# A change to a kernel

A Trainium2 kernel in Tile. Each change is traced through the code before it is run; then its result is given, and at the end why.

## The reference

~~~python
import jax, jax.numpy as jnp
from jax import lax
import numpy as np
D_MODEL = 1024
BATCH = 1
SEQ = 4096
DEPTH = 1
HEAD_DIM = 64
SB_HEADS = 8
SW_HEADS = 8
SW_KV_HEADS = 2
SB_WIDTH = SB_HEADS * HEAD_DIM
SW_WIDTH = SW_HEADS * HEAD_DIM
SW_KV_WIDTH = SW_KV_HEADS * HEAD_DIM
MIX_WIDTH = SB_WIDTH + SW_WIDTH
WINDOW = 128
BLOCK = 128
RMS_EPS = 1e-6
NEG_INF = -1e30
IN_SPLIT_SIZES = (SB_WIDTH, SB_WIDTH, SB_WIDTH, SB_WIDTH, SW_WIDTH, SW_KV_WIDTH, SW_KV_WIDTH, SW_WIDTH)
IN_WIDTH = 4 * SB_WIDTH + 2 * SW_WIDTH + 2 * SW_KV_WIDTH
kernel_name = "hymba_stickbreak_swa_sink_adaln"
def rmsnorm(x, g):
    xf = x.astype(jnp.float32)
    y = xf * lax.rsqrt(jnp.mean(xf * xf, axis=-1, keepdims=True) + RMS_EPS)
    return (y * g.astype(jnp.float32)).astype(x.dtype)
def alibi_slopes(n):
    return jnp.asarray([2.0 ** (-8.0 * (h + 1) / n) for h in range(n)], dtype=jnp.float32)
def stick_breaking_attention(q, k, v):
    S, Dh = q.shape[1], q.shape[3]
    scale = Dh ** -0.5
    outs = []
    for start in range(0, S, BLOCK):
        end = start + BLOCK
        qb = q[:, start:end]
        kb = k[:, :end]
        vb = v[:, :end]
        z = jnp.einsum('bqhd,bkhd->bhqk', qb, kb).astype(jnp.float32) * scale
        qpos = start + jnp.arange(BLOCK)[:, None]
        kpos = jnp.arange(end)[None, :]
        causal = kpos < qpos
        log_beta = jax.nn.log_sigmoid(z)
        log_1mb = jnp.where(causal, jax.nn.log_sigmoid(-z), 0.0)
        later = lax.cumsum(log_1mb, axis=3, reverse=True) - log_1mb
        w = jnp.where(causal, jnp.exp(log_beta + later), 0.0)
        outs.append(jnp.einsum('bhqk,bkhd->bqhd', w.astype(v.dtype), vb))
    return jnp.concatenate(outs, axis=1)
def sliding_window_sink_attention(q, k, v, sinks, slopes):
    B, S, H, Dh = q.shape
    Hkv = k.shape[2]
    G = H // Hkv
    nb = S // BLOCK
    qb = q.reshape(B, nb, BLOCK, Hkv, G, Dh)
    def band(t):
        tb = t.reshape(B, nb, BLOCK, Hkv, Dh)
        prev = jnp.pad(tb[:, :-1], ((0, 0), (1, 0), (0, 0), (0, 0), (0, 0)))
        return jnp.concatenate([prev, tb], axis=2)
    kb, vb = band(k), band(v)
    s = jnp.einsum('bnqhgd,bnshd->bhgnqs', qb, kb).astype(jnp.float32) * (Dh ** -0.5)
    r = jnp.arange(BLOCK)[:, None]
    j = jnp.arange(2 * BLOCK)[None, :]
    rel = (BLOCK + r - j)
    kpos = (jnp.arange(nb)[:, None, None] - 1) * BLOCK + j[None]
    valid = (rel >= 0)[None] & (rel < WINDOW)[None] & (kpos >= 0)
    m = slopes.reshape(Hkv, G)[:, :, None, None, None]
    logits = s - m * rel.astype(jnp.float32)
    logits = jnp.where(valid, logits, NEG_INF)
    sink = jnp.broadcast_to(sinks.astype(jnp.float32).reshape(1, Hkv, G, 1, 1, 1),
                            logits.shape[:-1] + (1,))
    p = jax.nn.softmax(jnp.concatenate([logits, sink], axis=-1), axis=-1)[..., :-1]
    o = jnp.einsum('bhgnqs,bnshd->bnqhgd', p.astype(v.dtype), vb)
    return o.reshape(B, S, H, Dh)
def setup_inputs(seed: int = 0) -> dict:
    key = jax.random.key(seed)
    ks = jax.random.split(key, 11)
    D = D_MODEL
    x = jax.random.normal(ks[0], (BATCH, SEQ, D), jnp.float32)
    c = jax.random.normal(ks[1], (BATCH, D), jnp.float32)
    w_ada = jax.random.normal(ks[2], (DEPTH, D, 3 * D), jnp.float32) * (0.5 * D ** -0.5)
    b_ada = jax.random.normal(ks[3], (DEPTH, 3 * D), jnp.float32) * 0.01
    norm_g = 1.0 + 0.01 * jax.random.normal(ks[4], (DEPTH, D), jnp.float32)
    w_in = jax.random.normal(ks[5], (DEPTH, D, IN_WIDTH), jnp.float32) * (D ** -0.5)
    sinks = jax.random.normal(ks[6], (DEPTH, SW_HEADS), jnp.float32) * 0.5
    w_out = jax.random.normal(ks[7], (DEPTH, MIX_WIDTH, D), jnp.float32) * (MIX_WIDTH ** -0.5)
    final_g = 1.0 + 0.01 * jax.random.normal(ks[8], (D,), jnp.float32)
    return {"x": x, "c": c, "w_ada": w_ada, "b_ada": b_ada, "norm_g": norm_g,
            "w_in": w_in, "sinks": sinks, "w_out": w_out, "final_g": final_g}
def reference(x, c, w_ada, b_ada, norm_g, w_in, sinks, w_out, final_g):
    B, S, _ = x.shape
    slopes = alibi_slopes(SW_HEADS)
    offsets = np.cumsum(IN_SPLIT_SIZES)[:-1].tolist()
    cond = jax.nn.silu(c)
    for l in range(DEPTH):
        mod = cond @ w_ada[l] + b_ada[l]
        shift, scale, gate = jnp.split(mod, 3, axis=-1)
        h = rmsnorm(x, norm_g[l]) * (1.0 + scale[:, None, :]) + shift[:, None, :]
        proj = h @ w_in[l]
        sb_q, sb_k, sb_v, sb_g, sw_q, sw_k, sw_v, sw_g = jnp.split(proj, offsets, axis=-1)
        y_sb = stick_breaking_attention(
            sb_q.reshape(B, S, SB_HEADS, HEAD_DIM),
            sb_k.reshape(B, S, SB_HEADS, HEAD_DIM),
            sb_v.reshape(B, S, SB_HEADS, HEAD_DIM)).reshape(B, S, SB_WIDTH)
        y_sb = y_sb * jax.nn.silu(sb_g)
        y_sw = sliding_window_sink_attention(
            sw_q.reshape(B, S, SW_HEADS, HEAD_DIM),
            sw_k.reshape(B, S, SW_KV_HEADS, HEAD_DIM),
            sw_v.reshape(B, S, SW_KV_HEADS, HEAD_DIM),
            sinks[l], slopes).reshape(B, S, SW_WIDTH)
        y_sw = y_sw * jax.nn.silu(sw_g)
        y = jnp.concatenate([y_sb, y_sw], axis=-1) @ w_out[l]
        x = x + gate[:, None, :] * y
    return rmsnorm(x, final_g)
_drawn_inputs = setup_inputs
def setup_inputs(seed=0):
    import zlib
    import numpy as np
    out = dict(_drawn_inputs(seed))
    spreads = {}
    factors = {'b_ada': 8.0, 'norm_g': 8.0, 'sinks': 200.0, 'final_g': 200.0}
    for name, (base, spread) in spreads.items():
        noise = np.random.default_rng([zlib.crc32(name.encode()), seed]).standard_normal(out[name].shape)
        drawn = base * np.exp(spread * noise) if base else spread * noise
        out[name] = __import__('jax').numpy.asarray(drawn.astype(out[name].dtype))
    for name, factor in factors.items():
        out[name] = (out[name] * factor).astype(out[name].dtype)
    return out
~~~

## The kernel

This version passes the check below. Parts that the changes do not touch are left out, as marked.

~~~python
from contextlib import ExitStack
import concourse.bass as bass
import concourse.tile as tile
from concourse import mybir
from concourse._compat import with_exitstack
F32 = mybir.dt.float32
F16 = mybir.dt.float16
BF16 = mybir.dt.bfloat16
I32 = mybir.dt.int32
AF = mybir.ActivationFunctionType
ALU = mybir.AluOpType
PSUM = bass.MemoryType.PSUM
DRAM = bass.MemoryType.DRAM
D = 1024
KD = D // 128
NCH = 26
SBQ, SBK, SBV, SBG, SWQ, SWK, SWV, SWG = 0, 4, 8, 12, 16, 20, 21, 22
T = 512
NB = T // 128
EPS = 1e-6
HS = 16.0
WS = 1024.0
PROJ = 1.0 / (HS * WS)
YS = 1.0 / 16.0
# ... lines 25 to 30 stand in the diff
        self.tc, self.nc = tc, tc.nc
        self.x, self.c, self.w_ada, self.b_ada, self.norm_g = x[0], c, w_ada[0], b_ada, norm_g
# ... lines 33 to 39 stand in the diff
        self.const = p
        d = ctx.enter_context(tc.tile_pool(name="dram", bufs=1, space=DRAM))
        self.wsc = [d.tile([128, KD, 2, 128], F16, name=f"wsc{i}") for i in range(NCH)]
        self.ident = p.tile([128, 128], F32, name="ident")
        self.wo = p.tile([128, KD, 2, D], F16, name="wo")
# ... lines 45 to 50 stand in the diff
        self.sink = p.tile([128, 8], F32, name="sink")
        self.nsink = p.tile([128, 8], F32, name="nsink")
        self.mh = p.tile([128, 1], F32, name="mh")
        self.alive = p.tile([128, 4], F32, name="alive")
    def open_work(self, ctx, sfx, bufs):
        self.P = {}
        for nm, n in bufs.items():
            kw = dict(space=PSUM) if nm in ("mm", "z", "pv") else {}
            self.P[nm] = ctx.enter_context(self.tc.tile_pool(name=nm + sfx, bufs=n, **kw))
    def f32t(self):
        return self.P["f"].tile([128, D], F32, tag="f", name="f")
    def mm(self):
        return self.P["mm"].tile([128, 512], F32, tag="mm", name="mm")
    def setup_small(self):
        nc = self.nc
        P = self.P
        rows = P["f"].tile([40, 128], F32, tag="f", name="rows")
        nc.sync.dma_start(out=rows[0:8, :], in_=self.c.rearrange("o (k p) -> (o k) p", p=128))
        nc.sync.dma_start(out=rows[8:16, :], in_=self.norm_g.rearrange("o (k p) -> (o k) p", p=128))
        nc.sync.dma_start(out=rows[16:40, :], in_=self.b_ada.rearrange("o (k p) -> (o k) p", p=128))
        nc.gpsimd.memset(self.ident, 0.0)
# ... lines 72 to 77 stand in the diff
        col = self.const.tile([128, 40], F32, name="col")
        nc.vector.tensor_copy(col, ps[:, 0:40])
        cond = self.const.tile([128, KD], F32, name="cond")
# ... lines 81 to 133 stand in the diff
        nc.vector.tensor_scalar(out=self.nsink, in0=self.sink, scalar1=-1.0, scalar2=None, op0=ALU.mult)
        rel = self.P["y32"].tile([128, 256], F32, tag="y32", name="rel")
        nc.gpsimd.iota(rel, pattern=[[-1, 256]], base=128, channel_multiplier=1,
                       allow_small_or_imprecise_dtypes=True)
        nc.vector.tensor_scalar(out=self.bias, in0=rel, scalar1=-1.0, scalar2=None, op0=ALU.mult)
        nc.gpsimd.affine_select(out=self.bias, in_=self.bias, pattern=[[-1, 256]], compare_op=ALU.is_ge,
                                fill=NEG, base=128, channel_multiplier=1)
        nc.gpsimd.affine_select(out=self.bias, in_=self.bias, pattern=[[1, 256]], compare_op=ALU.is_ge,
                                fill=NEG, base=-1, channel_multiplier=-1)
        nc.gpsimd.memset(self.d1, 1.0)
        nc.gpsimd.affine_select(out=self.d1, in_=self.d1, pattern=[[0, 4], [1, 256]], compare_op=ALU.is_ge,
                                fill=0.0, base=-128, channel_multiplier=-1)
# ... lines 146 to 208 stand in the diff
        nc.gpsimd.tensor_scalar(out=r, in0=ssq, scalar1=1.0 / D, scalar2=EPS, op0=ALU.mult, op1=ALU.add)
        nc.gpsimd.tensor_tensor(out=r, in0=r, in1=self.mh, op=ALU.pow)
        return r
    def x_load(self, src):
# ... lines 213 to 215 left out
    def ssq(self, xt):
        junk = self.P["h32"].tile([128, D], BF16, tag="h32", name="junk")
        ssq = self.P["sm"].tile([128, 1], F32, tag="ssq", name="ssq")
        self.nc.scalar.activation(junk, xt, AF.Square, accum_out=ssq)
        return self.rinv(ssq)
    def x_norm(self, xt):
        r = self.ssq(xt)
        self.nc.vector.tensor_scalar(out=xt, in0=xt, scalar1=r, scalar2=None, op0=ALU.mult)
    def x_items(self, s, row0):
# ... lines 225 to 238 stand in the diff
                for i in range(2):
                    kk = k + j
                    nc.tensor.transpose(ps[:, j * 256 + i * 128: j * 256 + (i + 1) * 128],
                                        st[2 * g + i][:, kk * 128:(kk + 1) * 128], self.ident)
            h = self.P["h32"].tile([128, 2, 256], F32, tag="h32", name="h32")
            for j in range(2):
                kk = k + j
                nc.scalar.activation(h[:, j, :], ps[:, j * 256:(j + 1) * 256], AF.Identity,
                                     bias=self.s16[:, kk:kk + 1], scale=self.a16[:, kk:kk + 1])
            cols = slice(g * 256, (g + 1) * 256)
            nc.vector.tensor_copy(hT[:, k:k + 2, 0, cols], h)
            nc.gpsimd.tensor_tensor(out=hT[:, k:k + 2, 1, cols], in0=h, in1=hT[:, k:k + 2, 0, cols], op=ALU.subtract)
        out = []
        for g in range(2):
            out.append(([(0.0, lambda g=g: load(g))], [(0.0, lambda g=g: norm(g))],
                        [(440.0, lambda g=g, k=k: tr(g, k)) for k in range(0, KD, 2)]))
        return out
    def chunk_items(self, s, c, evac):
        nc = self.nc
        st = {}
        items = []
# ... lines 260 to 266 stand in the diff
                    nc.tensor.matmul(out=ps, lhsT=w[:, k, a, :], rhs=hT[:, k, b, :],
                                     start=(k == 0 and i == 0), stop=(k == KD - 1 and i == 2))
            if k0 == KD - 2:
                evac(ps)
                del self.wq[(s, c)]
        for k0 in range(0, KD, 2):
            items.append((1300.0, lambda k0=k0: part(k0)))
        return items
    def split_heads(self, ps, dst, scale=(PROJ, PROJ)):
        nc = self.nc
        a, b = scale
        nc.scalar.activation(dst[0:64, 0], ps[0:64], AF.Copy, scale=a)
        nc.scalar.activation(dst[64:128, 1], ps[64:128], AF.Copy, scale=b)
        nc.vector.scalar_tensor_tensor(out=dst[64:128, 0], in0=ps[0:64], scalar=a, in1=dst[0:64, 0],
                                       op0=ALU.mult, op1=ALU.subtract)
        nc.vector.scalar_tensor_tensor(out=dst[0:64, 1], in0=ps[64:128], scalar=b, in1=dst[64:128, 1],
                                       op0=ALU.mult, op1=ALU.subtract)
    def evac_q(self, s, pair):
        def f(ps):
            nc = self.nc
            t = self.P["q"].tile([128, 2, 2, T], F16, tag="q", name="q")
# ... lines 288 to 293 left out
    def evac_k(self, s, pair, pool):
        def f(ps):
            t = self.P[pool].tile([128, 2, T], F16, tag=pool, name=pool)
# ... lines 297 to 299 left out
    def evac_g(self, s, pair):
        def f(ps):
            nc = self.nc
            t = self.P["gs"].tile([128, T], F32, tag="gs", name="gs")
# ... lines 304 to 307 left out
    def v_items(self, s, blk0):
        nc = self.nc
        st = {}
# ... lines 311 to 319 left out
        def part(tb, k0):
            if k0 == 0:
                st["ps"] = self.mm()
            hT, ps = self.hT[s], st["ps"]
# ... lines 324 to 329 left out
        def shared(tb):
            hT = self.hT[s]
# ... lines 332 to 344 left out
        items.append([(1350.0, lambda tb=tb: shared(tb)) for tb in range(NB)])
        return items
    def att_s1(self, s, pair, g, st):
        nc = self.nc
        P = self.P
# ... lines 350 to 352 left out
        kp = self.kp[4 if sw else pair]
# ... lines 354 to 373 left out
        if not sw:
            nb = P["nb"].tile([128, 4, 256], F32, tag="nb", name="nb")
            be = P["beta"].tile([128, 4, 256], F32, tag="beta", name="beta")
# ... lines 377 to 382 left out
            nc.vector.tensor_tensor_scan(out=nbf, data0=nbf, data1=d1, initial=1.0, op0=ALU.mult, op1=ALU.max)
            if self.general:
                nc.vector.tensor_copy(self.carry[:, 2 * g:2 * g + 2, 2 * pair:2 * pair + 2].rearrange("p i h -> p h i"),
                                      nb[:, :, 0].rearrange("p (h i) -> p h i", i=2))
            elif s * NB + 2 * g >= 2:
                nc.vector.tensor_tensor(out=self.alive, in0=self.alive, in1=nb[:, :, 0], op=ALU.max)
            nc.vector.tensor_tensor(out=be[:, :, 0:255], in0=be[:, :, 0:255], in1=nb[:, :, 1:256], op=ALU.mult)
            w = be
        else:
            sp = P["nb"].tile([128, 4, 256], F32, tag="nb", name="sp")
            p = P["beta"].tile([128, 4, 256], F32, tag="beta", name="p")
            nm = P["sm"].tile([128, 4], F32, tag="nm", name="nm")
            sm = P["sm"].tile([128, 4], F32, tag="smm", name="smm")
            es = P["sm"].tile([128, 4], F32, tag="es", name="es")
            h0 = (pair - 4) * 2
            first = (s == 0 and g == 0 and not self.general)
            for u in range(4):
                h = h0 + u // 2
                c0 = 128 if (first and u % 2 == 0) else 0
                bias = self.bias0 if (self.general and g == 0 and u % 2 == 0) else self.bias
                nc.vector.tensor_tensor_reduce(out=sp[:, u, c0:256], in0=z[:, u, c0:256], in1=bias[:, c0:256],
                                               scale=-2.0 ** -(h + 1), scalar=self.nsink[:, h:h + 1], op0=ALU.add, op1=ALU.min,
                                               accum_out=nm[:, u:u + 1])
            for u in range(4):
                c0 = 128 if (first and u % 2 == 0) else 0
                if c0:
                    nc.gpsimd.memset(p[:, u, 0:128], 0.0)
                nc.scalar.activation(p[:, u, c0:256], sp[:, u, c0:256], AF.Exp, scale=-1.0, bias=nm[:, u:u + 1],
                                     accum_out=sm[:, u:u + 1])
            sk = self.sink[:, h0:h0 + 2].unsqueeze(2).to_broadcast([128, 2, 2])
            nc.vector.tensor_tensor(out=es.rearrange("p (a b) -> p a b", b=2), in0=nm.rearrange("p (a b) -> p a b", b=2),
                                    in1=sk, op=ALU.add)
            nc.scalar.activation(es, es, AF.Exp)
            nc.vector.tensor_tensor(out=sm, in0=sm, in1=es, op=ALU.add)
            nc.vector.reciprocal(sm, sm)
            for u in range(4):
# ... lines 419 to 427 stand in the diff
    def att_s2(self, st):
        wT = st["wT"] = self.P["wT"].tile([128, 2, KD, 128], F16, tag="wT", name="wT")
        for e in range(2):
            self.nc.sync.dma_start_transpose(out=wT[:, e], in_=st["w"][:, e, :])
    def att_s3(self, s, pair, g, st, blk0):
        nc = self.nc
        sw = pair >= 4
        wT = st["wT"].rearrange("p e (h c) n -> p e h (c n)", h=2)
        pv = self.P["pv"].tile([128, 256], F32, tag="pv", name="pv")
        b = blk0 + 2 * g
        for n, (vb, c0, c1, o0) in enumerate(((b, 128, 384, 0), (b - 1, 0, 128, 0), (b + 1, 384, 512, 128))):
            v = self.v[vb]
            for i, (a, e) in enumerate(PASSES):
                for h in range(2):
                    vc = 512 + (pair - 4) // 2 * 64 if sw else pair * 128 + h * 64
                    nc.tensor.matmul(out=pv[h * 64:(h + 1) * 64, o0:o0 + c1 - c0], lhsT=v[:, a, vc:vc + 64],
                                     rhs=wT[:, e, h, c0:c1], start=(n == 0 and i == 0), stop=(n == 2 and i == 2),
                                     skip_group_check=True)
        cols = slice(g * 256, (g + 1) * 256)
        if self.general and not sw:
            nc.vector.tensor_copy(self.acc[:, pair, cols], pv)
            return
        self.gate(s, pair, g, pv)
    def gate(self, s, pair, g, pv):
        nc = self.nc
        if g == 0:
            self.yT[(s, pair)] = self.P["yT"].tile([128, 2, T], F16, tag="yT", name="yT")
        y = self.yT[(s, pair)]
        cols = slice(g * 256, (g + 1) * 256)
        y32 = self.P["y32"].tile([128, 256], F32, tag="y32", name="y32")
        nc.vector.tensor_tensor(out=y32, in0=pv, in1=self.g[(s, pair)][:, cols], op=ALU.mult)
        nc.vector.tensor_copy(y[:, 0, cols], y32)
        nc.gpsimd.tensor_tensor(out=y[:, 1, cols], in0=y32, in1=y[:, 0, cols], op=ALU.subtract)
    def o_items(self, s, tb, row0):
        nc = self.nc
        st = {}
        items = []
        rows = bass.ds(row0 + tb * 128, 128)
        def part(n, m0):
# ... lines 467 to 469 left out
            if m0 == 0:
                st["ps"] = self.mm()
            ps = st["ps"]
            for m in range(m0, m0 + 2):
                y = self.yT[(s, m)]
                for i, (a, b) in enumerate(PASSES):
                    nc.tensor.matmul(out=ps, lhsT=y[:, a, tb * 128:(tb + 1) * 128],
                                     rhs=self.wo[:, m, b, n * 512:(n + 1) * 512],
                                     start=(m == 0 and i == 0), stop=(m == 7 and i == 2))
            if m0 == 6:
                xt = st["x"]
                sl = slice(n * 512, (n + 1) * 512)
                nc.vector.scalar_tensor_tensor(out=xt[:, sl], in0=ps, scalar=OUTS, in1=xt[:, sl],
                                               op0=ALU.mult, op1=ALU.add)
                if n == 1:
                    r = self.ssq(xt)
                    nc.vector.scalar_tensor_tensor(out=xt, in0=xt, scalar=r, in1=self.fg, op0=ALU.mult, op1=ALU.mult)
                    nc.sync.dma_start(out=self.out[rows, :], in_=xt)
        for n in range(2):
# ... lines 489 to 499 stand in the diff
        self.hT, self.q, self.k, self.g, self.v, self.yT, self.wq = {}, {}, {}, {}, {}, {}, {}
        self.kp = [self.P["kp"].tile([128, 2, 128], F16, name=f"kp{i}") for i in range(5)]
# ... lines 502 to 508 stand in the diff
        self.setup_masks()
        for i in range(5):
            nc.gpsimd.memset(self.kp[i], 0.0)
        v0 = self.P["v"].tile([128, 2, 640], F16, tag="v", name="v")
# ... lines 513 to 525 stand in the diff
        last_group = {}
        for s in range(NS):
# ... lines 528 to 536 stand in the diff
            vo = [0, 1, 4, 2, 3]
            for i in vo[:nv]:
                add(vi[i])
            for p in range(1, 4):
                add(self.chunk_items(s, SWQ + p, self.evac_q(s, 4 + p)))
                pair_groups(s, 4 + p)
                if s > 0:
                    add(self.o_items(s - 1, p - 1, (s - 1) * T), last_group[s - 1])
                elif p < 3:
# ... lines 546 to 552 stand in the diff
                          self.chunk_items(s, SBQ + p, self.evac_q(s, p)),
                          self.chunk_items(s, SBG + p, self.evac_g(s, p))]
# ... lines 555 to 600 stand in the diff
        t = 0
        for i, (ns, f, after) in enumerate(fill):
            while done_s3[0] < after or (t < nt and due[t] <= start[i] and ready(t, i)):
                run_tick(t)
                t += 1
            f()
        while t < nt:
            run_tick(t)
            t += 1
    def reach_flag(self):
        nc = self.nc
        m = self.P["sm"].tile([128, 1], F32, tag="ssq", name="am")
        nc.vector.tensor_reduce(out=m, in_=self.alive, op=ALU.max, axis=mybir.AxisListType.X)
        ps = self.mm()
        nc.tensor.transpose(ps[0:1, 0:128], m, self.ident)
# ... lines 616 to 618 left out
    def older(self, qb, idx):
        nc = self.nc
        P = self.P
        kt = P["kv"].tile([128, 8, 128], F16, tag="ko", name="ko")
        vt = P["kv"].tile([128, 2, 512], F16, tag="vo", name="vo")
# ... lines 624 to 626 left out
        for h in range(8):
            for j in range(2):
                nc.tensor.matmul(out=z[:, h, :], lhsT=self.q[("G", h // 2)][:, j, h % 2, qb * 128:(qb + 1) * 128],
                                 rhs=kt[:, h, :], start=(j == 0), stop=(j == 1))
        st = {"w": P["w16"].tile([128, 2, D], F16, tag="w16", name="w16o")}
        for e in range(2):
            nb = P["nb"].tile([128, 4, 129], F32, tag="nb", name="nbo")
            be = P["beta"].tile([128, 4, 128], F32, tag="beta", name="beo")
# ... lines 635 to 639 left out
            nc.vector.memset(nb, 0.0)
            nc.scalar.activation(nb[:, :, 0:128], zz, AF.Sigmoid, scale=-0.125)
            nc.scalar.activation(be, zz, AF.Sigmoid, scale=0.125)
            nbf = nb.rearrange("p u n -> p (u n)")[:, ::-1]
            d1f = d1.rearrange("p u n -> p (u n)")[:, ::-1]
            nc.vector.tensor_tensor_scan(out=nbf, data0=nbf, data1=d1f, initial=1.0, op0=ALU.mult, op1=ALU.max)
            nc.vector.tensor_copy(cr, nb[:, :, 0])
            nc.vector.tensor_tensor(out=be, in0=be, in1=nb[:, :, 1:129], op=ALU.mult)
            w, t = be.rearrange("p u n -> p (u n)"), st["w"][:, :, 512 * e:512 * e + 512]
            nc.scalar.activation(t[:, 0], w, AF.Copy, scale=WS)
            nc.vector.scalar_tensor_tensor(out=t[:, 1], in0=w, scalar=WS, in1=t[:, 0], op0=ALU.mult, op1=ALU.subtract)
        self.att_s2(st)
        wT = st["wT"]
        pv = P["pv"].tile([128, 4, 128], F32, tag="pv", name="pvo")
        for p in range(4):
            for i, (a, b) in enumerate(PASSES):
                for h in range(2):
                    c = (2 * p + h) * 64
                    nc.tensor.matmul(out=pv[h * 64:(h + 1) * 64, p, :], lhsT=vt[:, a, c:c + 64],
                                     rhs=wT[:, b, 2 * p + h, :], start=(i == 0), stop=(i == 2), skip_group_check=True)
        acc = self.acc[:, :, qb * 128:(qb + 1) * 128]
        nc.vector.tensor_tensor(out=acc, in0=pv, in1=acc, op=ALU.add)
# ... lines 662 to 668 stand in the diff
        nblk = NS * NB + 3
        self.kd = dp.tile([nblk, 128, 8, 128], F16, name="kd")
        self.vd = dp.tile([nblk, 128, 2, 512], F16, name="vd")
        gp = self.P["gp"]
        self.acc = gp.tile([128, 4, T], F32, name="acc")
        self.carry = gp.tile([128, NB, 8], F32, name="carry")
        self.bias0 = gp.tile([128, 256], BF16, name="bias0")
        vprev = gp.tile([128, 2, 640], F16, name="vprev")
        self.kp = [self.P["kp"].tile([128, 2, 128], F16, name=f"kpg{i}") for i in range(5)]
        for t in self.kp + [vprev]:
            nc.vector.memset(t, 0.0)
        nc.vector.tensor_copy(self.bias0, self.bias)
        nc.vector.memset(self.bias0[:, 0:128], NEG)
        zero = self.P["f"].tile([128, 1024], F16, tag="f", name="zero")
# ... lines 683 to 685 left out
            nc.sync.dma_start(out=self.vd[i], in_=zero.rearrange("p (j n) -> p j n", n=512))
        def run(items):
            for _, f in items:
# ... lines 689 to 695 stand in the diff
                run(self.chunk_items("G", c, evac))
            def attend(pair):
# ... lines 698 to 703 stand in the diff
                for it in g:
                    run(it)
            self.v[-1] = vprev
            for it in self.v_items("G", 0):
                run(it)
            for tb in range(NB):
                nc.sync.dma_start(out=self.vd[bass.ds(s * NB + (tb + 3), 1)].rearrange("o p j n -> (o p) j n"),
                                  in_=self.v[tb][:, :, 0:512])
            chunk(SWK, self.evac_k("G", 4, "ksw"))
            for p in range(4):
                chunk(SWQ + p, self.evac_q("G", 4 + p))
                chunk(SWG + p, self.evac_g("G", 4 + p))
                attend(4 + p)
            for p in range(4):
                chunk(SBK + p, self.evac_k("G", p, "ksb"))
                kt = self.k[("G", p)]
                for tb in range(NB):
                    nc.sync.dma_start(
                        out=self.kd[bass.ds(s * NB + (tb + 3), 1), :, 2 * p:2 * p + 2, :].rearrange(
                            "o p h n -> (o p) h n"),
                        in_=kt[:, :, tb * 128:(tb + 1) * 128])
                chunk(SBQ + p, self.evac_q("G", p))
                chunk(SBG + p, self.evac_g("G", p))
                attend(p)
            with tc.For_i(0, s * NB + 2, 1) as jj:
                for qb in range(NB):
                    idx = nc.s_assert_within(s * NB - jj + (qb + 1), 0, NS * NB + 2,
                                             skip_runtime_bounds_check_because="jj is at most s * NB + 1")
                    self.older(qb, idx)
            for p in range(4):
                for g in range(2):
                    self.gate("G", p, g, self.acc[:, p, g * 256:(g + 1) * 256])
            for tb in range(NB):
# ... lines 737 to 743 stand in the diff
    with tc.If(reach > 0):
        with ExitStack() as gctx:
            kn.run_general(gctx)
@with_exitstack
def body(ctx, tc, x, c, w_ada, b_ada, norm_g, w_in, sinks, w_out, final_g, out):
    kn = Kern(tc, x, c, w_ada, b_ada, norm_g, w_in, sinks, w_out, final_g, out)
    kn.open_const(ctx)
    with ExitStack() as wctx:
        kn.open_work(wctx, "", BUFS)
# ... lines 753 to 756 left out
_INS = ["x", "c", "w_ada", "b_ada", "norm_g", "w_in", "sinks", "w_out", "final_g"]
def kernel(**inputs):
# ... lines 759 to 763 left out
    for name in _INS:
        a = _np.ascontiguousarray(inputs[name])
        arrays[f"in_{name}_dram"] = a
        args.append(nc.dram_tensor(f"in_{name}_dram", a.shape, mybir.dt.from_np(a.dtype), kind="ExternalInput").ap())
    args.append(nc.dram_tensor("out_0_dram", tuple(inputs["x"].shape), F32, kind="ExternalOutput").ap())
# ... lines 769 to 772 left out
~~~

## The check

Each version is built for the chip and then run in the instruction-level simulator with its race detector on. The run must end, and the outputs must be finite and agree with the reference within bounds. A version can fail by a data race, a semaphore race, a deadlock, NaN or inf, wrong values, a read of memory that it has not written, or a refusal by the build. The simulator fills memory that was never written with NaN and refuses most reads of bytes that still belong to an earlier tile. Tile gives a tile its slot at its first write; tiles of one tag take their slots in the order in which the code first writes them, while other ready work may be reordered; a deadlock over slots is found when the kernel is built.

## Change 1, to the kernel above

~~~diff
--- before.py
+++ after.py
@@ -25,6 +25,7 @@
 OUTS = 1.0 / (YS * WS)
 NEG = -1e30
 TICK = 5200.0
+LAG, LAG2 = 7000.0, 2000.0
 PASSES = ((0, 0), (0, 1), (1, 0))
 class Kern:
     def __init__(self, tc, x, c, w_ada, b_ada, norm_g, w_in, sinks, w_out, final_g, out):
@@ -33,7 +34,7 @@
         self.w_in, self.sinks, self.w_out, self.final_g, self.out = w_in[0], sinks, w_out[0], final_g, out[0]
         self.S = self.x.shape[0]
         self.NS = self.S // T
-        self.general, self.wfirst = False, True
+        self.general = False
     def open_const(self, ctx):
         tc, nc = self.tc, self.nc
         p = ctx.enter_context(tc.tile_pool(name="const", bufs=1))
@@ -45,6 +46,7 @@
         self.wv = p.tile([128, KD, 2, 640], F16, name="wv")
         self.bias = p.tile([128, 256], BF16, name="bias")
         self.d1 = p.tile([128, 4, 256], BF16, name="d1")
+        self.ones = p.tile([128, 1], F32, name="ones")
         self.fg = p.tile([128, D], F32, name="fg")
         self.a16 = p.tile([128, KD], F32, name="a16")
         self.s16 = p.tile([128, KD], F32, name="s16")
@@ -72,6 +74,7 @@
         nc.gpsimd.affine_select(out=self.ident, in_=self.ident, pattern=[[-1, 128]],
                                 compare_op=ALU.not_equal, fill=1.0, base=0, channel_multiplier=1)
         nc.vector.memset(self.mh, -0.5)
+        nc.vector.memset(self.ones, 1.0)
         nc.vector.memset(self.alive, 0.0)
         ps = self.mm()
         nc.tensor.transpose(ps[:, 0:40], rows[:, :], self.ident[0:40, 0:40])
@@ -81,53 +84,64 @@
         nc.scalar.activation(cond, col[:, 0:8], AF.Sigmoid)
         nc.vector.tensor_tensor(out=cond, in0=cond, in1=col[:, 0:8], op=ALU.mult)
         self.col, self.cond = col, cond
-    def mod_load(self, which, j, st):
-        c0 = which * D + j * 128
-        self.nc.sync.dma_start(out=st, in_=self.w_ada[:, c0:c0 + 128].rearrange("(k p) n -> p k n", p=128))
-    def mod_mm(self, ps, j, st):
-        for k in range(KD):
-            self.nc.tensor.matmul(out=ps[:, j:j + 1], lhsT=st[:, k, :], rhs=self.cond[:, k:k + 1],
-                                  start=(k == 0), stop=(k == KD - 1))
-    def mod_add(self, which, ps):
+    def mod_part(self, which, k, st):
+        nc = self.nc
+        acc = self.fg
+        ck = self.cond[:, k:k + 1]
+        if k == 0:
+            nc.vector.tensor_scalar(out=acc, in0=st, scalar1=ck, scalar2=None, op0=ALU.mult)
+        else:
+            nc.vector.scalar_tensor_tensor(out=acc, in0=st, scalar=ck, in1=acc, op0=ALU.mult, op1=ALU.add)
+    def mod_load(self, which, k, st):
+        self.nc.sync.dma_start(out=st, in_=self.w_ada[k * 128:(k + 1) * 128, which * D:(which + 1) * D])
+    def mod_cols(self, which):
+        nc = self.nc
+        ps = self.P["pv"].tile([128, 512], F32, tag="pv", name="modps")
+        for j in range(KD):
+            nc.tensor.matmul(out=ps[:, j:j + 1], lhsT=self.fg[:, j * 128:(j + 1) * 128], rhs=self.ones[:, 0:1],
+                             start=True, stop=True)
         mod = self.const.tile([128, KD], F32, name=f"mod{which}")
         o = 16 + which * KD
-        self.nc.vector.tensor_tensor(out=mod, in0=ps[:, 0:KD], in1=self.col[:, o:o + KD], op=ALU.add)
+        nc.vector.tensor_tensor(out=mod, in0=ps[:, 0:KD], in1=self.col[:, o:o + KD], op=ALU.add)
         return mod
     def setup_x0(self):
         nc = self.nc
-        stage = self.wo.rearrange("p m e n -> p m (e n)").bitcast(F32).rearrange("p m (k n) -> p m k n", n=128)
+        stage = self.wo.rearrange("p m e n -> p m (e n)").bitcast(F32)
         xs = [self.x_load(self.x[b * 128:(b + 1) * 128, :]) for b in range(2)]
-        for j in range(KD):
-            self.mod_load(1, j, stage[:, j])
+        for k in range(KD):
+            self.mod_load(1, k, stage[:, k])
         xs += [self.x_load(self.x[b * 128:(b + 1) * 128, :]) for b in range(2, NB)]
+        for k in range(KD):
+            self.mod_load(0, k, stage[:, k])
         xT = self.P["hT"].tile([128, KD, T], F32, tag="hT", name="xT")
-        for t in xs:
+        for t in xs[:2]:
             self.x_norm(t)
+        for k in range(KD):
+            self.mod_part(1, k, stage[:, k])
+        for t in xs[2:]:
+            self.x_norm(t)
+        scale = self.mod_cols(1)
+        nc.vector.tensor_scalar(out=self.a16, in0=scale, scalar1=1.0, scalar2=HS, op0=ALU.add, op1=ALU.mult)
+        nc.vector.tensor_tensor(out=self.a16, in0=self.a16, in1=self.col[:, 8:16], op=ALU.mult)
         for k in range(KD):
             ps = self.mm()
             for b in range(NB):
                 nc.tensor.transpose(ps[:, b * 128:(b + 1) * 128], xs[b][:, k * 128:(k + 1) * 128], self.ident)
-            nc.vector.tensor_copy(xT[:, k, :], ps)
-        ps = self.P["pv"].tile([128, 512], F32, tag="pv", name="modps")
-        for j in range(KD):
-            self.mod_mm(ps, j, stage[:, j])
-        scale = self.mod_add(1, ps)
-        nc.vector.tensor_scalar(out=self.a16, in0=scale, scalar1=1.0, scalar2=HS, op0=ALU.add, op1=ALU.mult)
-        nc.vector.tensor_tensor(out=self.a16, in0=self.a16, in1=self.col[:, 8:16], op=ALU.mult)
-        for j in range(KD):
-            self.mod_load(0, j, stage[:, j])
-        ps = self.P["pv"].tile([128, 512], F32, tag="pv", name="modps")
-        for j in range(KD):
-            self.mod_mm(ps, j, stage[:, j])
-        shift = self.mod_add(0, ps)
+            nc.scalar.activation(xT[:, k, :], ps, AF.Identity, scale=self.a16[:, k:k + 1])
+        self.stage_load()
+        self.stage_load()
+        self.stage_load()
+        for k in range(KD):
+            self.mod_part(0, k, stage[:, k])
+        shift = self.mod_cols(0)
+        self.stage_split()
         nc.vector.tensor_scalar(out=self.s16, in0=shift, scalar1=HS, scalar2=None, op0=ALU.mult)
-        self.advance_w()
+        self.spare = xT
         hT = self.hT[0] = self.P["hT"].tile([128, KD, 2, T], F16, tag="hT", name="hT")
         for k in range(KD):
-            nc.scalar.activation(xT[:, k, :], xT[:, k, :], AF.Identity, bias=self.s16[:, k:k + 1],
-                                 scale=self.a16[:, k:k + 1])
-            nc.vector.tensor_copy(hT[:, k, 0, :], xT[:, k, :])
-            nc.vector.tensor_tensor(out=hT[:, k, 1, :], in0=xT[:, k, :], in1=hT[:, k, 0, :], op=ALU.subtract)
+            nc.scalar.activation(hT[:, k, 0, :], xT[:, k, :], AF.Identity, bias=self.s16[:, k:k + 1])
+            nc.vector.scalar_tensor_tensor(out=hT[:, k, 1, :], in0=xT[:, k, :], scalar=self.s16[:, k:k + 1],
+                                           in1=hT[:, k, 0, :], op0=ALU.add, op1=ALU.subtract)
     def setup_masks(self):
         nc = self.nc
         nc.sync.dma_start(out=self.sink, in_=self.sinks.to_broadcast([128, 8]))
@@ -146,63 +160,72 @@
     def setup_wo_items(self):
         nc = self.nc
         st = {}
-        def view(t):
-            return t.rearrange("p (k n) -> p k n", n=128)
         def load(i):
             if i >= 2 * KD:
                 return
-            t = st[i] = self.f32t()
+            t = st[i] = self.spare.rearrange("p (a b) t -> p a (b t)", b=2)[:, i % 4, :]
             if i < KD:
-                self.mod_load(2, i, view(t))
+                self.mod_load(2, i, t)
             else:
                 nc.sync.dma_start(out=t, in_=self.w_out[(i - KD) * 128:(i - KD + 1) * 128, :])
         def gates(i):
-            if i == 0:
-                st["ps"] = self.P["pv"].tile([128, 512], F32, tag="pv", name="modps")
-            self.mod_mm(st["ps"], i, view(st.pop(i)))
+            self.mod_part(2, i, st.pop(i))
             if i == KD - 1:
-                gate = self.mod_add(2, st["ps"])
                 gb = st["gb"] = self.fg
                 for k in range(KD):
-                    gc = self.P["y32"].tile([128, 128], F32, tag="y32", name="gc")
-                    nc.vector.tensor_copy(gc, gate[:, k:k + 1].to_broadcast([128, 128]))
-                    ps = self.P["pv"].tile([128, 512], F32, tag="pv", name="gps")
-                    nc.tensor.matmul(out=ps[:, 0:128], lhsT=gc, rhs=self.ident, start=True, stop=True)
-                    nc.vector.tensor_copy(gb[:, k * 128:(k + 1) * 128], ps[:, 0:128])
+                    sl = gb[:, k * 128:(k + 1) * 128]
+                    nc.vector.scalar_tensor_tensor(out=sl, in0=self.ident, scalar=self.col[:, 32 + k:33 + k], in1=sl,
+                                                   op0=ALU.mult, op1=ALU.add)
+                ones = self.f32t()[:, 0:128]
+                nc.vector.memset(ones, 1.0)
+                pss = [self.mm(), self.mm()]
+                for n in range(2):
+                    nc.tensor.matmul(out=pss[n], lhsT=ones, rhs=gb[:, n * 512:(n + 1) * 512], start=True, stop=True)
+                for n in range(2):
+                    nc.vector.tensor_scalar(out=gb[:, n * 512:(n + 1) * 512], in0=pss[n], scalar1=WS, scalar2=None,
+                                            op0=ALU.mult)
         def wo(i):
             t = st.pop(i)
             m = i - KD
-            nc.vector.scalar_tensor_tensor(out=t, in0=t, scalar=WS, in1=st["gb"], op0=ALU.mult, op1=ALU.mult)
+            nc.gpsimd.tensor_tensor(out=t, in0=t, in1=st["gb"], op=ALU.mult)
             nc.scalar.activation(self.wo[:, m, 0, :], t, AF.Copy)
-            nc.vector.tensor_tensor(out=self.wo[:, m, 1, :], in0=t, in1=self.wo[:, m, 0, :], op=ALU.subtract)
+            nc.gpsimd.tensor_tensor(out=self.wo[:, m, 1, :], in0=t, in1=self.wo[:, m, 0, :], op=ALU.subtract)
         def first():
             load(0)
+            load(1)
         def step(i):
-            load(i + 1)
+            load(i + 2)
             gates(i) if i < KD else wo(i)
         return [(0.0, first)] + [(0.0, lambda i=i: step(i)) for i in range(2 * KD)] + [(0.0, self.load_fg)]
-    def split_chunk(self, c, dst):
-        nc = self.nc
-        st = self.f32t().rearrange("p (k n) -> p k n", n=128)
-        nc.sync.dma_start(out=st, in_=self.w_in[:, c * 128:(c + 1) * 128].rearrange("(k p) n -> p k n", p=128))
+    def stage_load(self):
+        if self.spos[0] < len(self.sorder):
+            c = self.sorder[self.spos[0]]
+            self.spos[0] += 1
+            st = self.f32t().rearrange("p (k n) -> p k n", n=128)
+            self.nc.sync.dma_start(out=st, in_=self.w_in[:, c * 128:(c + 1) * 128].rearrange("(k p) n -> p k n", p=128))
+            self.staged.append(st)
+    def stage_split(self):
+        nc = self.nc
+        if self.spos[1] >= self.spos[0]:
+            return
+        c = self.sorder[self.spos[1]]
+        self.spos[1] += 1
+        st = self.staged.pop(0)
+        if SBV <= c < SBV + 4:
+            dst = self.wv[:, :, :, (c - SBV) * 128:(c - SBV + 1) * 128]
+        elif c == SWV:
+            dst = self.wv[:, :, :, 512:640]
+        else:
+            dst = self.wq[(0, c)] = self.P["w"].tile([128, KD, 2, 128], F16, tag="w", name="w")
         nc.scalar.activation(dst[:, :, 0, :], st, AF.Copy, scale=WS)
         nc.vector.scalar_tensor_tensor(out=dst[:, :, 1, :], in0=st, scalar=WS, in1=dst[:, :, 0, :],
                                        op0=ALU.mult, op1=ALU.subtract)
         nc.sync.dma_start(out=self.wsc[c][:], in_=dst)
     def w_prefetch(self, s, c):
-        nc = self.nc
-        t = self.P["w"].tile([128, KD, 2, 128], F16, tag="w", name="w")
-        if self.wfirst and s == 0:
-            self.split_chunk(c, t)
-        else:
-            nc.sync.dma_start(out=t, in_=self.wsc[c][:])
-        self.wq[(s, c)] = t
+        t = self.wq[(s, c)] = self.P["w"].tile([128, KD, 2, 128], F16, tag="w", name="w")
+        self.nc.sync.dma_start(out=t, in_=self.wsc[c][:])
     def load_fg(self):
         self.nc.sync.dma_start(out=self.fg, in_=self.final_g.unsqueeze(0).to_broadcast([128, D]))
-    def split_wv(self):
-        for i in range(4):
-            self.split_chunk(SBV + i, self.wv[:, :, :, i * 128:(i + 1) * 128])
-        self.split_chunk(SWV, self.wv[:, :, :, 512:640])
     def rinv(self, ssq):
         nc = self.nc
         r = self.P["sm"].tile([128, 1], F32, tag="r", name="r")
@@ -225,14 +248,14 @@
         nc = self.nc
         st = {}
         def load(g):
-            if g == 0:
-                self.hT[s] = self.P["hT"].tile([128, KD, 2, T], F16, tag="hT", name="hT")
             for b in (2 * g, 2 * g + 1):
                 st[b] = self.x_load(self.x[bass.ds(row0 + b * 128, 128), :])
         def norm(g):
             for b in (2 * g, 2 * g + 1):
                 self.x_norm(st[b])
         def tr(g, k):
+            if g == 0 and k == 0:
+                self.hT[s] = self.P["hT"].tile([128, KD, 2, T], F16, tag="hT", name="hT")
             hT = self.hT[s]
             ps = self.mm()
             for j in range(2):
@@ -260,7 +283,9 @@
         def part(k0):
             if k0 == 0:
                 st["ps"] = self.mm()
-                self.advance_w()
+                self.advance_w(s)
+            elif k0 == 4 and s == 0 and self.spos[1] < 11:
+                self.advance_w(s)
             w, hT, ps = self.wq[(s, c)], self.hT[s], st["ps"]
             for k in range(k0, k0 + 2):
                 for i, (a, b) in enumerate(PASSES):
@@ -419,9 +444,10 @@
                 nc.gpsimd.tensor_scalar(out=p[:, u, :], in0=p[:, u, :], scalar1=sm[:, u:u + 1], scalar2=1.0,
                                         op0=ALU.mult, op1=ALU.mult)
             w = p
-        self.split_w(w.rearrange("p u n -> p (u n)"), st)
-    def split_w(self, w, st):
-        nc = self.nc
+        st["w32"] = w.rearrange("p u n -> p (u n)")
+    def split_w(self, st):
+        nc = self.nc
+        w = st["w32"]
         t = st["w"] = self.P["w16"].tile([128, 2, D], F16, tag="w16", name="w16")
         nc.scalar.activation(t[:, 0], w, AF.Copy, scale=WS)
         nc.vector.scalar_tensor_tensor(out=t[:, 1], in0=w, scalar=WS, in1=t[:, 0], op0=ALU.mult, op1=ALU.subtract)
@@ -489,11 +515,13 @@
             for m0 in range(0, 8, 2):
                 items.append((1300.0, lambda n=n, m0=m0: part(n, m0)))
         return items
-    def advance_w(self):
-        if self.wpos < len(self.worder):
-            s, c = self.worder[self.wpos]
+    def advance_w(self, s):
+        if s == 0 and self.spos[1] < len(self.sorder):
+            self.stage_load()
+            self.stage_split()
+        elif s != "G" and self.wpos < len(self.worder):
+            self.w_prefetch(*self.worder[self.wpos])
             self.wpos += 1
-            self.w_prefetch(s, c)
     def main(self):
         nc = self.nc
         NS = self.NS
@@ -502,7 +530,9 @@
         order = [SWK] + [SWG + p for p in range(4)] + [SWQ + p for p in range(4)]
         for p in range(4):
             order += [SBK + p, SBQ + p, SBG + p]
-        self.worder = [(s, c) for s in range(NS) for c in order]
+        self.worder = [(s, c) for s in range(1, NS) for c in order]
+        self.sorder = [SWK, SWG, SWG + 1, SWG + 2, SBV, SWG + 3, SBV + 1, SWQ, SBV + 2, SBV + 3, SWV] + order[6:]
+        self.spos, self.staged = [0, 0], []
         self.wpos = 0
         self.vready = {-1}
         self.setup_small()
@@ -513,13 +543,17 @@
         nc.gpsimd.memset(v0, 0.0)
         self.v[-1] = v0
         self.setup_x0()
-        self.advance_w()
+        self.stage_load()
+        self.stage_split()
         fill = []
         ticks = []
         self.groups = []
+        extra = []
         def add(items, after=-1):
             for ns, f in items:
                 fill.append((ns, f, after))
+                if extra and len(fill) % 2:
+                    fill.append((0.0, extra.pop(0)[1], -1))
         def pair_groups(s, pair):
             for g in range(2):
                 self.groups.append((len(fill), s, pair, g))
@@ -528,9 +562,9 @@
             add(self.chunk_items(s, SWK, self.evac_k(s, 4, "ksw")))
             for p in range(4):
                 add(self.chunk_items(s, SWG + p, self.evac_g(s, 4 + p)))
-                if s == 0 and p == 1:
-                    add([(0.0, self.split_wv)])
             vi = self.v_items(s, s * NB)
+            if s == 0:
+                extra += self.setup_wo_items()
             add(self.chunk_items(s, SWQ, self.evac_q(s, 4)))
             pair_groups(s, 4)
             nv = 5 if s else 3
@@ -546,7 +580,6 @@
                     add(vi[vo[2 + p]])
             if s > 0:
                 add(self.o_items(s - 1, 3, (s - 1) * T), last_group[s - 1])
-            wo = self.setup_wo_items() if s == 0 else []
             xi = self.x_items(s + 1, (s + 1) * T) if s + 1 < NS else []
             for p in range(4):
                 chunks = [self.chunk_items(s, SBK + p, self.evac_k(s, p, "ksb")),
@@ -555,46 +588,50 @@
                 for j, ch in enumerate(chunks):
                     for it in ch:
                         add([it])
-                        if wo:
-                            add([wo.pop(0)])
-                    if xi and p in (1, 2) and j < 2:
-                        add(xi[p - 1][j])
+                    pg = p - (1 if s == 0 else 0)
+                    if xi and pg in (0, 1) and j == 2:
+                        add(xi[pg][0])
+                    if xi and pg in (1, 2) and j == 0:
+                        add(xi[pg - 1][1])
                 pair_groups(s, p)
-                if xi and p in (1, 2):
-                    add(xi[p - 1][2])
+                if xi and pg in (1, 2):
+                    add(xi[pg - 1][2])
+            assert not extra
             last_group[s] = len(self.groups) - 1
         for tb in range(NB):
             add(self.o_items(NS - 1, tb, (NS - 1) * T), last_group[NS - 1])
         G = self.groups
         state = [dict() for _ in G]
-        nt = 2 * len(G) + 2
+        nt = 2 * len(G) + 4
         done_s3 = [-1]
         def run_tick(t):
             g = t // 2
-            if t % 2 == 0:
+            if t % 2 == 1:
                 if g < len(G):
-                    _, s, p, gg = G[g]
-                    self.att_s1(s, p, gg, state[g])
+                    self.split_w(state[g])
+                    self.att_s2(state[g])
                 return
-            if g >= 1:
-                _, s, p, gg = G[g - 1]
-                self.att_s3(s, p, gg, state[g - 1], s * NB)
-                state[g - 1] = None
-                done_s3[0] = g - 1
+            if g >= 2:
+                _, s, p, gg = G[g - 2]
+                self.att_s3(s, p, gg, state[g - 2], s * NB)
+                state[g - 2] = None
+                done_s3[0] = g - 2
             if g < len(G):
-                self.att_s2(state[g])
+                _, s, p, gg = G[g]
+                self.att_s1(s, p, gg, state[g])
         def ready(t, i):
             g = t // 2
+            ok = True
             if t % 2 == 0:
-                return g >= len(G) or G[g][0] <= i
-            if g >= 1:
-                _, s, p, gg = G[g - 1]
-                return (s * NB + 2 * gg + 1) in self.vready
-            return True
+                ok = g >= len(G) or G[g][0] <= i
+                if g >= 2:
+                    _, s, p, gg = G[g - 2]
+                    ok = ok and (s * NB + 2 * gg + 1) in self.vready
+            return ok
         start = [0.0]
         for ns, _, _ in fill:
             start.append(start[-1] + ns)
-        pr = [start[G[2 * n][0]] for n in range(len(G) // 2)]
+        pr = [start[G[2 * n][0]] + (LAG if G[2 * n][2] >= 4 else LAG2) for n in range(len(G) // 2)]
         pr.append(pr[-1] + 16000.0)
         due = [pr[j // 4] + (j % 4) * min(TICK, (pr[j // 4 + 1] - pr[j // 4]) / 4.0) for j in range(2 * len(G))]
         due += [pr[-1]] * (nt - len(due))
@@ -662,7 +699,7 @@
     def run_general(self, ctx):
         tc, nc = self.tc, self.nc
         NS = self.NS
-        self.general, self.wfirst = True, False
+        self.general = True
         self.open_work(ctx, "g", dict(f=3, hT=1, w=2, q=4, ksb=1, ksw=1, kp=1, v=4, nb=1, beta=1, w16=1, wT=1, gs=5,
                                       h32=1, y32=1, yT=8, sm=4, d1=1, kv=1, gp=1, mm=4, z=1, pv=2))
         dp = ctx.enter_context(tc.tile_pool(name="dramg", bufs=1, space=DRAM))
@@ -689,7 +726,6 @@
                 f()
         with tc.For_i(0, NS, 1) as s:
             self.hT, self.q, self.k, self.g, self.v, self.yT, self.wq = {}, {}, {}, {}, {}, {}, {}
-            self.worder, self.wpos = [], 0
             row0 = s * T
             def chunk(c, evac):
                 self.w_prefetch("G", c)
@@ -698,6 +734,7 @@
                 for g in range(2):
                     st = {}
                     self.att_s1("G", pair, g, st)
+                    self.split_w(st)
                     self.att_s2(st)
                     self.att_s3("G", pair, g, st, 0)
             for g in self.x_items("G", row0):
@@ -737,7 +774,7 @@
                 run(self.o_items("G", tb, row0))
             nc.vector.tensor_copy(vprev, self.v[NB - 1])
             nc.vector.tensor_copy(self.bias0, self.bias)
-BUFS = dict(f=4, hT=2, w=3, q=2, ksb=2, ksw=1, kp=1, v=5, nb=1, beta=2, w16=1, wT=1, gs=5, h32=2, y32=1, yT=12, sm=2,
+BUFS = dict(f=4, hT=2, w=3, q=2, ksb=2, ksw=1, kp=1, v=5, nb=1, beta=1, w16=1, wT=2, gs=5, h32=2, y32=1, yT=12, sm=2,
             mm=4, z=1, pv=2)
 def finish(tc, kn):
     reach = tc.nc.values_load(kn.flag[0:1, 0:1], min_val=0, max_val=1)
~~~

### Trace

1. The diff, hunk by hunk.
 - Constants and `__init__`: `LAG, LAG2` are new and `wfirst` is dropped.
 - Const pool: `self.ones` is [128,1] F32, set by `nc.vector.memset(self.ones, 1.0)`.
 - Modulation: `mod_mm` and `mod_add` become `mod_part` (VectorE accumulation in `self.fg`) and `mod_cols` (a matmul against ones into a `pv` tile). `mod_load` now takes row blocks of `w_ada`.
 - `setup_x0`: reordered. Both loads go through `stage`, a view of `self.wo`; `xT` is pre-scaled and kept as `self.spare`.
 - `setup_wo_items`: stages in `spare`, builds the gate with a ones matmul, and moves work to gpsimd.
 - `split_chunk` and `split_wv` become `stage_load` and `stage_split` (tags `f`, `w`).
 - `x_items`: the `hT` tile is created at the first transpose.
 - `chunk_items` and `advance_w`: a new prefetch pace for s = 0.
 - `att_s1` and `split_w`: `split_w` moves to its own tick.
 - `main`: `sorder`, `extra`, and a tick schedule with s3 two groups behind.
 - General path: it calls `split_w` explicitly. BUFS: beta 2→1, wT 1→2.

2. Size of `stage`. `self.wo` is [128, 8, 2, 1024] F16, 4096 bytes per k. The view `"p m e n -> p m (e n)"` with `.bitcast(F32)` is [128, 8, 1024] F32. `mod_load` writes `self.w_ada[k * 128:(k + 1) * 128, which * D:(which + 1) * D]`, which is [128, 1024] F32. So `stage[:, k]` holds exactly one load and the eight loads of one `which` fill all of `wo`. There is no second half for another `which`.

3. Do both loads fit in time? The order of the code in `setup_x0` is:
 - `self.mod_load(1, k, stage[:, k])` for k = 0..7;
 - x loads for blocks 2 and 3;
 - `self.mod_load(0, k, stage[:, k])` for k = 0..7;
 - `x_norm` of `xs[:2]`;
 - `self.mod_part(1, k, stage[:, k])` for k = 0..7.

 Trip k = 0: bytes 0..4095 of `wo` receive columns 1024..2047 of rows 0..127, then columns 0..1023 of the same rows, and then `mod_part(1, 0, ...)` reads them. Trip k = 3 does the same at bytes 12288..16383, and k = 7 at 28672..32767. No reader of the first load stands between the two writes. In the removed code the loads of `which` 0 came after `mod_mm` had consumed those of `which` 1.

4. Could the dependency tracker rescue the first load? Tile derives its write-after-write and read-after-write edges from the traced order. The second load waits for the first, and `mod_part(1, k)` waits for the second, the last writer of those bytes. All accesses are ordered, so this is no race; the bytes are written, so it is no unwritten read. The value read is the shift block.

5. What follows from it. `mod_part(1, ...)` accumulates cond times the shift columns. `scale = self.mod_cols(1)` then adds `col[:, 24:32]`, the scale part of `b_ada`. Hence `a16 = (1 + cond @ w_shift + b_scale) * HS * norm_g`. The later `mod_part(0, ...)` reads the same data, correctly, for the shift. Nothing reloads columns 1024..2047 afterwards: `setup_wo_items` loads only `which` 2.

6. Is the difference large enough? `w_ada` is drawn at 0.5·D^-0.5 and cond is silu of a normal, so each product has a spread of about 0.3. The two column blocks are independent draws, so the factor 1 + scale is off by around 0.4 in every channel. `a16` multiplies `hT` for every block of every s, and `norm_g` is near 8. Queries, keys, values and gates all change. The final rmsnorm removes only a common factor per row, not a per-channel error inside the attention.

7. The rest of the modulation. In `mod_cols`, out[m, j] sums `fg[p, j*128+m]` over p, which is the right column layout. For the gate, `ident * col[:, 32+k] + sl` puts the bias on the diagonal, and the ones matmul sums it onto every partition. The two `pss` are one bank each of the four `mm` slots. gpsimd touches only SBUF here. `self.ones` and `self.col` are written in `setup_small` before use.

8. `spare` and the hT pool (2 slots). `xT` and `hT[0]` hold both. `setup_wo_items` gives 18 extras, and `add` puts one after almost every fill from the SWQ chunk on, so they end well before the first `tr` of s = 1 writes `hT[1]`. `i % 4` with `load(i + 2)` reuses a slot whose item i - 2 was already processed.

9. Stage order. Before the fill, `spos` is [4, 2]. SWK splits indices 2 and 3, SWG 4 and 5, SWG+1 6 and 7, SWG+2 8 and 9, SWG+3 10. So all of `wv` exists before the v items, and SWQ (index 7) before its chunk. From SWQ on each chunk splits the next one. At SBG+3 `spos[1]` is 26, equal to `len(sorder)`, so `(1, SWK)` is prefetched. With `w=3`, SWG+2 waits for the SWK matmuls, which do not wait for it. No missing key and no cycle here.

10. Tag `f` with 4 slots. In s = 0 after SBG+1, two staged tiles plus x0 and x1 are live. The next stage load waits for a split, and x2 waits for `tr(0)`, which needs only x0 and x1. No cycle.

11. Ticks. `beta` is filled at tick 2g and read by `split_w` at 2g+1, before the next `att_s1`, so one slot serves. `wT` of g is written at 2g+1 and read at 2g+4; groups g-1 and g are live at once, which is two slots. The last s3 is tick 2·len(G)+2, below `nt`. Does `v` (5 slots) block? The tile of block 4 probably needs block -1 released before `att_s3` of the last pair is reached in code order; its allocation lines are left out. That s3 needs older `wT`, `v` and `pv`, none of them from block 4, so the scheduler may run it first. It closes as a delay on the printed lines.

12. Weighing. The overwrite of `stage` in steps 3 to 5 is certain on every schedule, since the tracked order itself enforces it. The slot questions of steps 8 to 11 give no cycle. The forecast is a run that ends with finite outputs, built on a wrong `scale`, outside the bounds.

Verdict before the run: it gives wrong values (chance of passing: 3 in 100).

### Result

The version gave wrong values.

~~~text
output 0 (1, 4096, 1024): relative error 1.067e+00 (under 2e-2 is asked for); farthest at (0, 3203, 504): -1713.406494140625 for 790.6810913085938
~~~

## Trying a fix

Step 3 of the trace found it: `self.mod_load(0, k, stage[:, k])` replaces the scale columns before `self.mod_part(1, k, stage[:, k])` reads them. The wrong `a16` enters every row of output 0, hence relative error 1.067e+00 and -1713.406494140625 for 790.6810913085938 at (0, 3203, 504).

~~~diff
--- before.py
+++ after.py
@@ -112,6 +112,4 @@
             self.mod_load(1, k, stage[:, k])
         xs += [self.x_load(self.x[b * 128:(b + 1) * 128, :]) for b in range(2, NB)]
-        for k in range(KD):
-            self.mod_load(0, k, stage[:, k])
         xT = self.P["hT"].tile([128, KD, T], F32, tag="hT", name="xT")
         for t in xs[:2]:
@@ -119,4 +117,5 @@
         for k in range(KD):
             self.mod_part(1, k, stage[:, k])
+            self.mod_load(0, k, stage[:, k])
         for t in xs[2:]:
             self.x_norm(t)
~~~

Each shift load now follows the read of the scale block in the same 4096 bytes, so Tile makes it wait for that read, and `mod_part(0, k, ...)` still comes later. No tile or slot is added. The new wait ends at `mod_part(1, k, ...)`, which needs only its own load and `cond`, so no cycle arises. The remaining risk is a second numeric fault in the gate or weight staging, hidden by the large error; the printed lines show none. Chance of passing: 90 in 100.

The patched version passed the check.

The run confirms that reading each scale block before its refill cures the fault in the simulator's check; the patched version was not run on a chip. "needs only its own load and `cond`" is false: for k > 0 `mod_part(1, k, ...)` also reads `acc`, left by part k - 1. No cycle follows. The patch gives up issuing the shift loads before the scale blocks are read. No other printed place needs mending.

## Why change 1 failed

Tile orders conflicting accesses to the same bytes of one tile as the code writes them, so a block of a tile that is refilled in place must be consumed before the refill in code order. The rule is the code's own. Before the change, `mod_mm` for `which` 1 stood ahead of the loads of `which` 0. A chip would be harmed too: the program itself asks for the wrong operand.

The trace in hindsight. The forecast was right. Steps 2 to 5 decided it, and they hold. Step 6's spread of about 0.3 recounts: 0.5 times an rms of about 0.6 for silu of a normal, and about 0.4 between two independent draws. Step 9's 26 entries recount as 11 plus 15. Step 11 rested on a guess, "probably needs block -1 released", since the `v` allocation is left out. The failing version reached its outputs, and the patched version passed with the same slots, so the questions of steps 8 to 11 became neither a deadlock nor a second fault.

To carry over. When a change moves loads earlier to prefetch into a staging view, count how many loads the view holds and check that each block's reader comes before its next writer in code order. Tile's ordering preserves such an overwrite instead of reporting it.
